# A change to a kernel

A Trainium2 kernel in raw Bass. Each change is traced through the code before it is run; then its result is given, and at the end why.

## The inputs

From the reference program:

~~~python
D_MODEL = 1024
BATCH = 1
SEQ = 512
DEPTH = 2
DEC_BATCH = 8
DEC_SEQ = 1
PAST_LEN = 256
PAGE_SIZE = 128
N_PAGES = PAST_LEN // PAGE_SIZE
HEAD_DIM = 64
W_A = D_MODEL // 2
W_B = D_MODEL - W_A
H_A = W_A // HEAD_DIM
H_B = W_B // HEAD_DIM
H_IDX = 4
D_IDX = 64
TOPK_MAX = 256
D_FF = 4 * D_MODEL
ROPE_THETA = 10000.0
EPS = 1e-6
Q_BLOCK = 128
RET_CHUNK = 128
COL_SIZES = (W_A, W_A, W_A, H_IDX * D_IDX, D_IDX, H_IDX, W_B, W_B, W_B, W_B)
N_IN = sum(COL_SIZES)
kernel_name = "hymba_dsa_retention_decoder_step"
F32 = jnp.float32
_drawn_inputs = setup_inputs
def setup_inputs(seed: int = 0) -> dict:
    key = jax.random.key(seed)
    ks = jax.random.split(key, 20)
    used = DEC_BATCH * N_PAGES
    n_pool = used + max(1, used // 4)
    nrm = jax.random.normal
    def gain(k, shape):
        return 1.0 + 0.05 * nrm(k, shape, F32)
    page_table = jax.random.permutation(ks[0], n_pool)[:used].reshape(DEC_BATCH, N_PAGES).astype(jnp.int32)
    return {
        "x_prompt": nrm(ks[1], (BATCH, SEQ, D_MODEL), F32),
        "x_sample": nrm(ks[2], (DEC_BATCH, DEC_SEQ, D_MODEL), F32),
        "cache_k": nrm(ks[3], (DEPTH, n_pool, PAGE_SIZE, H_A, HEAD_DIM), F32),
        "cache_v": nrm(ks[4], (DEPTH, n_pool, PAGE_SIZE, H_A, HEAD_DIM), F32),
        "cache_kidx": nrm(ks[5], (DEPTH, n_pool, PAGE_SIZE, D_IDX), F32),
        "state_ret": nrm(ks[6], (DEPTH, DEC_BATCH, H_B, HEAD_DIM, HEAD_DIM), F32),
        "page_table": page_table,
        "w_in": nrm(ks[7], (DEPTH, D_MODEL, N_IN), F32) * D_MODEL ** -0.5,
        "w_out": nrm(ks[8], (DEPTH, D_MODEL, D_MODEL), F32) * D_MODEL ** -0.5,
        "g_ret": gain(ks[9], (DEPTH, W_B)),
        "g_mix_pre": gain(ks[10], (DEPTH, D_MODEL)),
        "g_mix_post": gain(ks[11], (DEPTH, D_MODEL)),
        "g_ffn_pre": gain(ks[12], (DEPTH, D_MODEL)),
        "g_ffn_post": gain(ks[13], (DEPTH, D_MODEL)),
        "w_up": nrm(ks[14], (DEPTH, D_MODEL, D_FF), F32) * D_MODEL ** -0.5,
        "w_down": nrm(ks[15], (DEPTH, D_FF, D_MODEL), F32) * D_FF ** -0.5,
    }
def setup_inputs(seed=0):
    import zlib
    import numpy as np
    out = dict(_drawn_inputs(seed))
    spreads = {}
    factors = {}
    for name, (base, spread) in spreads.items():
        noise = np.random.default_rng([zlib.crc32(name.encode()), seed]).standard_normal(out[name].shape)
        drawn = base * np.exp(spread * noise) if base else spread * noise
        out[name] = __import__('jax').numpy.asarray(drawn.astype(out[name].dtype))
    for name, factor in factors.items():
        out[name] = (out[name] * factor).astype(out[name].dtype)
    return out
~~~

## The kernel

This version passes the check below. Parts that the changes do not touch are left out, as marked.

~~~python
import numpy as np
import concourse.bass as bass
from concourse import mybir
from contextlib import ExitStack
F32 = mybir.dt.float32
I32 = mybir.dt.int32
ALU = mybir.AluOpType
ACT = mybir.ActivationFunctionType
AX_X = mybir.AxisListType.X
D = 1024
DEPTH = 2
SEQ = 512
# ... lines 13 to 18 left out
NH = 8
NI = 4
FF = 4 * D
P = 128
# ... lines 23 to 26 left out
NT = SEQ // P
# ... lines 28 to 30 left out
W = 512
# ... lines 32 to 44 left out
P_SLOTS = 4
# ... lines 46 to 48 left out
MARK = -3e38
ATT_SCALE = HD ** -0.5
# ... lines 51 to 136 left out
PER_LAYER = dict(
    proj_done=40, tok_mm=2, tr_mm=19, ts_mm=3, dot_mm=12, sdot_mm=1, wm_mm=1, ssc_mm=1, cache_used=16,
    vrep_mm=1, spt_mm=1, att_mm=32, pt_mm=32, pv_mm=32, as_mm=1, ra_mm=8, su_mm=4, o_mm=4, bt_mm=5, mt_done=16,
    stat_mm=6, st_mm=168, tok_std=6, proj_read=40, tr_read=19, ts_read=3, dot_read=12, srelu_done=1,
    wm_ready=1, sp_exp=2, vrep_ready=2, spt_ready=1, p_exp=32, pt_ready=32, as_read=1, blk_read=4, gate_exp=5,
    gstd_ready=5, bt_read=5, sq_ready=64, wo_read=16, std_ready=6, h_ready=32, p1_ready=24, c11_act=20, f11_ready=16,
    f22_ready=16, f21_ready=16, f12_ready=16, rtok_ready=2, rope_done=25, wx_ready=1, comb_done=12, bias_ready=3,
    ssc_read=1, sbias_ready=1, smx_ready=2, sp_ready=2, om_ready=2, att_read=32, p_ready=32, gate_ready=5,
    kbd_ready=4, attm_ready=8, sbd_ready=4, qtd_ready=3, o_read=5, gvar_ready=5, b_ready=5, sret_ready=1, sopart=1,
    rstd_ready=6, x_ready=32, hn_ready=16, ht_ready=16, u2_ready=24, u3_ready=24, c22_ready=24, c21_ready=24,
    c12_ready=24, ft_ready=64, c11_dve=4, dn_ready=16, knew_done=8, gain_ready=5, osq_ready=5,
    pads_ready=2, sq_used=54, s_ready=96, kidx_in=256, gains_in=32, state_in=16, out_ki=32, out_k=32, out_v=32,
    out_r=48, bounce=64, bounce_o=16, w_slot0=208, w_slot1=208, w_slot2=224, w_slot3=224, c_slot0=128, c_slot1=128,
    c_slot2=128, c_slot3=128)
def item_bank(n):
    return n % 2
def square_first(norm, h, k):
    return [s for s in SQUARES if s[0:2] == (norm, h)][0] == (norm, h, k)
def square_direct(norm, h, k):
    return (norm, h) == (4, 1) and k in (4, 6)
def squares_of(layer):
    return [s for s in SQUARES if s[0] < 5 or layer < DEPTH - 1]
def square_number(layer, norm, h, k):
    order = squares_of(layer)
    n = order.index((norm, h, k)) + 1
    return n, sum(1 for s in order[0:n] if not square_first(*s) and not square_direct(*s))
def counter():
    n = {}
    def up(sem):
        n[sem.num] = n.get(sem.num, 0) + 1
        return n[sem.num]
    return n, up
def build(nc, x, w_idx, w_all, gains, g_first, g_ret, cache_k, cache_v, cache_ki, state, pages, tab_cos, tab_sin,
          dmask, k_decay, q_decay, c_decay, s_gamma, ident, expand, select, diag, causal, sum_parts,
          y, k_out, v_out, ki_out, ret_out, ks_out, vs_out, kis_out, rets_out):
    ctx = ExitStack()
    with ctx:
        def sb(name, shape, dt=F32):
            return ctx.enter_context(nc.sbuf_tensor(name, shape, dt))
        x_feat = sb("x_feat", [P, KD, TOK])
        h_feat = sb("h_feat", [P, KD, TOK])
        mix = sb("mix", [P, KD, TOK])
        wring = [sb(f"wring{i}", [P, UNIT]) for i in range(SLOTS)]
        BIG = 4 * TILES * W + 3 * 4 * SEQ
        FFT, SUM_AT, SUM_SET = (KD + FT) * TOK, BIG + 2368, 1024
        arena = sb("arena", [P, BIG + CSLOTS * 4 * L + 3 * W + 256 + 384 + 512])
        big = arena[:, 0:BIG]
        osb = big[:, 0:KD * TOK].rearrange("p (j n) -> p j n", n=TOK)
        ff = big[:, KD * TOK:(FT + KD) * TOK].rearrange("p (j n) -> p j n", n=TOK)
        TW = 2 * WIDE + SEQ // 2
        def sums_of(a, at, n):
            v = a[:, at:at + n * TW].rearrange("p (j n) -> p j n", n=TW)
            return v[:, :, 0:WIDE], v[:, :, WIDE:2 * WIDE], v[:, :, 2 * WIDE:TW]
        ft2, ft3, ft4 = sums_of(arena, FFT, FT // 2)
        at = [0]
        def part(size, **kw):
            at[0] += size
            return big[:, at[0] - size:at[0]].rearrange("p (t n) -> p t n", **kw)
        kT = part(4 * SEQ, n=SEQ)
        zr = [part(TILES * W, n=W) for _ in range(2)]
        v_tok = part(TILES * W, n=W)
        gate = part(TILES * W, n=W)
        qT = part(4 * SEQ, n=SEQ)
        kbd = part(NT * W, n=W)
        mix_flat = mix.rearrange("p j n -> p (j n)")
        ht2, ht3, ht4 = sums_of(mix_flat, 0, KD // 2)
        p1_more = sb("p1_more", [P, EARLY - P1_SLOTS, WIDE])
        p1_more_flat = p1_more.rearrange("p i n -> p (i n)")
        qiT = kbd[:, 0:2, :]
        kdup = sb("kdup", [P, NT, P])
        wi = sb("wi", [P, TILES, NI])
        causal_bias = sb("causal_bias", [P, P])
        CACHE = CSLOTS * 4 * L
        sel_bias = arena[:, BIG + CACHE + 3 * W:BIG + CACHE + 3 * W + 256 + 384 + 512]
        masks = [causal_bias[:, 0:P], sel_bias[:, 0:256], sel_bias[:, 256:640], sel_bias[:, 640:1152]]
        top8 = sb("top8", [P, 8])
        s_sbw = [sb(f"s_sb{i}", [P, TOK]) for i in range(2)]
        s_sb = [a[:, 0:W] for a in s_sbw]
        p_sbw = [sb(f"p_sb{i}", [P, TOK]) for i in range(2)]
        p_sb = [a[:, 0:W] for a in p_sbw] + [p1_more_flat[:, i * W:(i + 1) * W] for i in range(P_SLOTS - 2)]
        pt_sbw = [sb("pt_sb0", [P, TOK]), sb("pt_sb1", [P, 2 * WIDE])]
        pt_sb = [a[:, 0:W] for a in pt_sbw]
        temps = arena[:, BIG + CACHE:BIG + CACHE + 3 * W]
        sqr = [pt_sbw[1][:, i * WIDE:(i + 1) * WIDE] for i in range(2)]
        attm = temps[:, 0:NH * P].rearrange("p (h n) -> p h n", n=P)
        qTd = temps[:, NH * P:NH * P + 4 * P].rearrange("p (h n) -> p h n", n=P)
        raw = [temps[:, i * W:(i + 1) * W] for i in range(3)]
        rt = p_sb
        s_bd = sb("s_bd", [P, 4, P])
        s_tmp = s_sb[0][:, 0:4 * HD].rearrange("p (h d) -> p h d", d=HD)
        mx = sb("mx", [P, 2]); neg_mx = sb("neg_mx", [P, 2])
        rsum = sb("rsum", [P, 2]); rinv = sb("rinv", [P, 2])
        gn_mu = sb("gn_mu", [P, TILES, NH]); gn_var = sb("gn_var", [P, TILES, NH])
        ssum, std, upd = pt_sbw[0], s_sbw[0], s_sbw[1]
        rstd_post, rstd_ffn = p_sbw[0], sb("rstd_ffn", [P, TOK])
        u2s = [std[:, 0:WIDE], p_sbw[1][:, 0:WIDE]]
        u3s = [upd[:, 0:WIDE], rstd_ffn[:, 0:WIDE]]
        p1s = sb("p1s", [P, P1_SLOTS, WIDE])
        p1_flat = p1s.rearrange("p i n -> p (i n)")
        rope_tmp = osq = rstd_ffn[:, 0:W]
        std_tok = sb("std_tok", [P, TILES])
        rtok = sb("rtok", [P, 3, TILES])
        gate_flat = gate.rearrange("p t n -> p (t n)")
        kit = gate_flat[0:HD, 0:NB * L].rearrange("p (b k) -> p b k", k=L)
        qis = sb("qis", [HD, NB, 32])
        wx = sb("wx", [NB, 2, P]); wm = sb("wm", [P, 2, NB])
        rs = p1_flat[:, 0:2 * L].rearrange("p (g k) -> p g k", k=L)
        works = p1_flat[0:NB, 2 * L:3 * L]; bias_s = p1_flat[0:NB, 3 * L:4 * L]
        tops = sb("tops", [NB, 8])
        qs = sb("qs", [P, NB, P]); kTs = sb("kTs", [P, 4, NB])
        caches = arena[:, BIG:BIG + CACHE]
        cring = [caches[:, i * 4 * L:(i + 1) * 4 * L] for i in range(CSLOTS)]
        st = caches[:, 0:2048]
        ps_s = rs
        mxs = sb("mxs", [P, 2]); nms = sb("nms", [P, 2]); sms = sb("sms", [P, 2]); ris = sb("ris", [P, 2])
        vrep = gate[:, 0:2, :]
        pts = gate[:, 2, :].rearrange("p (i n) -> p i n", n=P)
        qr = sb("qr", [P, 32]); kr = sb("kr", [P, 32]); vr = sb("vr", [P, HD])
        op = sb("op", [P, HD]); op2 = caches[0:NB, 2048:3072].rearrange("p (h j e) -> p h j e", h=NH, j=2); o_s = s_sb[1][0:NB]
        gcol = sb("gcol", [P, 4, KD]); gfirst = sb("gfirst", [P, KD]); gret = sb("gret", [P, W])
        cosT = sb("cosT", [P, TILES, HD]); sinT = sb("sinT", [P, TILES, HD])
        dm = sb("dm", [P, NH, P]); kdec = sb("kdec", [P, NH]); qdec = sb("qdec", [P, 4, P])
        cdec = sb("cdec", [P, 4]); gam = sb("gam", [P, 1])
        idn = sb("idn", [P, P]); exps = sb("exps", [NB, 2, P]); sel = sb("sel", [P, 2, NB])
        dg = sb("dg", [P, NH]); ones = sb("ones", [P, P]); eps = sb("eps", [P, 1])
        pg = sb("pg", [1, NB * NPAGES], I32)
        ps = ctx.enter_context(nc.psum_tensor("ps", [P, 8, 512], F32))
        per_layer = {}
        def sem(name):
            s = ctx.enter_context(nc.semaphore(name))
            if name in PER_LAYER:
                per_layer[s.num] = PER_LAYER[name]
            return s
        const_in = sem("const_in"); tabs_in = sem("tabs_in"); zeroed = sem("zeroed"); y_out = sem("y_out")
        x_in = [sem(f"x_in{i}") for i in range(len(X_CUTS) - 1)]
        gfirst_in = sem("gfirst_in")
        first_w = [sem(f"first_w{i}") for i in range(len(W_CUTS) - 1)]
        pages_in = sem("pages_in")
        first_sq = sem("first_sq")
        first_sum = sem("first_sum")
        first_h = sem("first_h")
        gains_in = sem("gains_in")
        next_w = [sem(f"next_w{i}") for i in range(2)]
        kidx_in = sem("kidx_in")
        state_in = sem("state_in")
        last_upd = sem("last_upd")
        y_mm = sem("y_mm")
        y_read = sem("y_read")
        sq_ready = sem("sq_ready")
        sq_used = sem("sq_used")
        stat_mm = sem("stat_mm")
        std_ready = sem("std_ready")
        rstd_ready = sem("rstd_ready")
        tok_mm = sem("tok_mm")
        tok_std = sem("tok_std")
        rtok_ready = sem("rtok_ready")
        h_ready = sem("h_ready")
        proj_done = sem("proj_done")
        proj_read = sem("proj_read")
        rope_done = sem("rope_done")
        tr_mm = sem("tr_mm")
        tr_read = sem("tr_read")
        ts_mm = sem("ts_mm")
        ts_read = sem("ts_read")
        dot_mm = sem("dot_mm")
        dot_read = sem("dot_read")
        comb_done = sem("comb_done")
        sdot_mm = sem("sdot_mm")
        srelu_done = sem("srelu_done")
        wx_ready = sem("wx_ready")
        wm_mm = sem("wm_mm")
        wm_ready = sem("wm_ready")
        ssc_mm = sem("ssc_mm")
# ... lines 310 to 324 left out
        att_mm = sem("att_mm")
        att_read = sem("att_read")
        p_exp = sem("p_exp")
# ... lines 328 to 380 left out
        dve_step = sem("dve_step")
# ... lines 382 to 401 left out
        def past(s):
            return now[0] * per_layer.get(s.num, 0)
# ... lines 404 to 512 left out
        def _(pe):
# ... lines 514 to 679 left out
            def attend(i):
# ... lines 681 to 695 left out
                if i < NT * NH and i % 2 == 0:
# ... lines 697 to 699 left out
                    else:
                        pe.wait_ge(att_read, past(att_read) + i)
                    for e in range(2):
                        rr = slice(e * HD, (e + 1) * HD)
                        mm(ps[:, 4 + e, 0:(b + 1) * P], qT[rr, h // 2, b * P:(b + 1) * P], kT[rr, h // 2, 0:(b + 1) * P],
                           start=True, stop=True).then_inc(att_mm, 1)
                if 3 <= i < NT * NH + 3:
# ... lines 707 to 712 left out
                    for m in range(j // NH + 1):
                        last = nc.tensor.transpose(ps[:, 2 + j % 2, m * P:(m + 1) * P], p_sb[j % P_SLOTS][:, m * P:(m + 1) * P], idn[:])
# ... lines 715 to 802 left out
            def beside_vb(i, k):
                if i == 0 and k % 2:
                    if k == 1:
                        pe.wait_ge(rope_done, past(rope_done) + 5 * TILES)
                        pe.wait_ge(att_read, past(att_read) + NT * NH)
# ... lines 808 to 942 left out
        def _(act):
# ... lines 944 to 948 left out
            for k in range(KD):
                act.wait_ge(x_in[cut_of(X_CUTS, k)], 16)
                nc.scalar.activation(h_feat[:, k, :], x_feat[:, k, :], ACT.Copy, scale=gfirst[:, k:k + 1]).then_inc(first_h, 1)
# ... lines 952 to 986 left out
                act.wait_ge(tok_mm, past(tok_mm) + h + 1)
                if h == 0:
                    nc.scalar.activation(std_tok[:, 0:2], ps[:, 6, 0:2], ACT.Sqrt, bias=eps[:]).then_inc(tok_std, 1)
                else:
                    nc.scalar.activation(std_tok[:, 2:NT], ps[:, 7, 2:NT], ACT.Sqrt, bias=eps[:]).then_inc(tok_std, 1)
                    for q4 in range(0, P, 32):
                        rr = slice(q4, q4 + NB)
                        nc.scalar.activation(std_tok[rr, NT:TILES], ps[rr, 7, NT:TILES], ACT.Sqrt, bias=eps[rr]).then_inc(tok_std, 1)
            def next_input(h, k):
                act.wait_ge(x_ready, past(x_ready) + (2 + h) * KD + k + 1)
                nc.scalar.activation(h_feat[:, k, HALVES[h]], x_feat[:, k, HALVES[h]], ACT.Copy,
                                     scale=gcol[:, 3, k:k + 1]).then_inc(h_ready, 1)
            def next_square(h, k):
                square(5, h, k, x_feat[:, k, HALVES[h]])
            def normed(norm, h, k, n):
                act.wait_ge(x_ready, past(x_ready) + n)
                nc.scalar.activation(h_feat[:, k, HALVES[h]], x_feat[:, k, HALVES[h]], ACT.Copy,
                                     scale=gcol[:, 1, k:k + 1]).then_inc(h_ready, 1)
                square(norm, h, k, x_feat[:, k, HALVES[h]])
            def evacuate(c, i):
                t = tile_order(c)[i]
                n, r = c * TILES + i, rows(t)
                if (c, i) in ((0, 0), (0, 2)):
                    act.wait_ge(rtok_ready, past(rtok_ready) + (2 if i else 1))
                act.wait_ge(proj_done, past(proj_done) + n + 1)
                if c in (3, 7):
                    dst, sc = v_tok[0:r, t, :], 0
                elif c == 6:
                    dst, sc = gate[0:r, t, :], 0
                else:
                    m = {0: 0, 1: 1, 2: 2, 4: 3, 5: 4}[c] * TILES + t
                    if m >= 3:
                        act.wait_ge(rope_done, past(rope_done) + m - 2)
                    dst, sc = raw[m % 3][0:r, 0:(W if c else W_IDX - NI)], (1 if c == 5 else 0)
                pieces = sample_cols(c) if t == NT else [(0, W if c else W_IDX)]
                for g, (c0, c1) in enumerate(pieces):
                    rr, end = slice(32 * g, 32 * g + r), (W if c else W_IDX - NI)
                    if c1 > end:
                        nc.scalar.activation(wi[0:r, t, :], ps[rr, proj_bank(n), end - c0:c1 - c0], ACT.Copy,
                                             scale=rtok[rr, 2, t:t + 1]).then_inc(act_step, 1)
                        act.wait_ge(act_step, up(act_step))
                        c1 = end
                    done = proj_read if g == len(pieces) - 1 else act_step
                    nc.scalar.activation(dst[:, c0:c1], ps[rr, proj_bank(n), 0:c1 - c0], ACT.Copy,
                                         scale=rtok[rr, sc, t:t + 1]).then_inc(done, 1)
                    act.wait_ge(done, up(done))
                if c == 6:
                    if t >= 3:
                        act.wait_ge(gate_ready, past(gate_ready) + t - 2)
                    elif t == 0:
                        act.wait_ge(rope_done, past(rope_done) + 5 * TILES)
                    nc.scalar.activation(raw[t % 3][0:r], gate[0:r, t, :], ACT.Exp, scale=-1.0).then_inc(gate_exp, 1)
                    act.wait_ge(gate_exp, up(gate_exp))
            def take_groups(dsts):
                for d in dsts:
                    act.wait_ge(tr_mm, counts.get(tr_read.num, 0) + 1)
                    src = ps[:, 4 + (counts.get(tr_read.num, 0) - past(tr_read)) % 2, :]
                    if d is kdup:
                        keys = src[0:HD].rearrange("p (b n) -> p b n", n=P)
                        nc.scalar.activation(kdup[0:HD], keys, ACT.Copy).then_inc(act_step, 1)
                        act.wait_ge(act_step, up(act_step))
                        nc.scalar.activation(kdup[HD:P], keys, ACT.Copy).then_inc(tr_read, 1)
                        act.wait_ge(tr_read, up(tr_read))
                    else:
                        nc.scalar.activation(d, src, ACT.Copy).then_inc(tr_read, 1)
                        act.wait_ge(tr_read, up(tr_read))
            def attend(i):
                if i >= 12 and (i - 12) % NH == 0:
                    block_out((i - 12) // NH)
                if 3 <= i < NT * NH + 3:
                    j = i - 3
                    act.wait_ge(pt_mm, past(pt_mm) + j + 1)
                    if j >= 2:
                        act.wait_ge(pv_mm, past(pv_mm) + j - 1)
                    n = (j // NH + 1) * P
                    nc.scalar.activation(pt_sb[j % 2][:, 0:n], ps[:, 2 + j % 2, 0:n], ACT.Copy).then_inc(pt_ready, 1)
                    act.wait_ge(pt_ready, up(pt_ready))
                if i < NT * NH:
                    n = (i // NH + 1) * P
                    act.wait_ge(att_read, past(att_read) + i + 1)
                    nc.scalar.activation(p_sb[i % P_SLOTS][:, 0:n], s_sb[i % 2][:, 0:n], ACT.Exp,
                                         bias=neg_mx[:, i % 2:i % 2 + 1], scale=ATT_SCALE,
                                         accum_out=rsum[:, i % 2:i % 2 + 1]).then_inc(p_exp, 1)
                    act.wait_ge(p_exp, up(p_exp))
            def block_out(b):
                act.wait_ge(pv_mm, past(pv_mm) + NH * (b + 1))
                nc.scalar.activation(mix[:, 0:4, b * P:(b + 1) * P], ps[:, 6 + b % 2, :].rearrange("p (h n) -> p h n", h=4),
                                     ACT.Copy).then_inc(blk_read, 1)
                act.wait_ge(blk_read, up(blk_read))
            def gn_root(t):
                act.wait_ge(gvar_ready, past(gvar_ready) + t + 1)
                r = rows(t)
                nc.scalar.activation(gn_var[0:r, t, :], gn_var[0:r, t, :], ACT.Sqrt, bias=eps[0:r], scale=1.0 / HD).then_inc(gstd_ready, 1)
                act.wait_ge(gstd_ready, up(gstd_ready))
            def turned(t):
                act.wait_ge(bt_mm, past(bt_mm) + t + 1)
                r = rows(t)
                nc.scalar.activation(mix[:, 4:8, token_cols(t)], ps[:, 3, 0:4 * r].rearrange("p (h n) -> p h n", h=4),
                                     ACT.Copy).then_inc(bt_read, 1)
                act.wait_ge(bt_read, up(bt_read))
            def take_item(n):
                kind, m, h, u = ITEMS[n]
                act.wait_ge(mt_done, past(mt_done) + n + 1)
                bank = ps[:, item_bank(n), 0:span(h)]
                square(2, h, m, bank)
                nc.scalar.activation(osb[:, m, HALVES[h]], bank, ACT.Copy, scale=gcol[:, 0, m:m + 1]).then_inc(wo_read, 1)
                act.wait_ge(wo_read, up(wo_read))
            def keep_p1(q):
                act.wait_ge(st_mm, past(st_mm) + product_number(q, 1))
                if q >= EARLY:
                    act.wait_ge(u3_ready, past(u3_ready) + q - P1_SLOTS + 1)
                nc.scalar.activation(p1_at(q)[:, 0:SEQ // 2], ps[:, BANKS[q]["X"], 0:SEQ // 2], ACT.Copy).then_inc(p1_ready, 1)
                act.wait_ge(p1_ready, up(p1_ready))
            def take_c11(q):
                m, h = quad(q, "11")
                act.wait_ge(st_mm, past(st_mm) + product_number(q, 2))
                src = ps[:, BANKS[q]["X"], 0:SEQ // 2]
                if STAGES[q][0] == "up":
                    f = ff[:, m, HALVES[h]]
                    nc.scalar.activation(f, src, ACT.Relu).then_inc(c11_act, 1)
                    act.wait_ge(c11_act, up(c11_act))
                    nc.scalar.activation(f, f, ACT.Square).then_inc(f11_ready, 1)
                    act.wait_ge(f11_ready, up(f11_ready))
                else:
                    nc.scalar.activation(osb[:, m, HALVES[h]], src, ACT.Copy).then_inc(c11_act, 1)
                    act.wait_ge(c11_act, up(c11_act))
            def relu_square(q, which, summed, done):
                m, h = quad(q, which)
                f = ff[:, m, HALVES[h]]
                act.wait_ge(summed, past(summed) + q + 1)
                nc.scalar.activation(f, f, ACT.Relu).then_inc(act_step, 1)
                act.wait_ge(act_step, up(act_step))
                nc.scalar.activation(f, f, ACT.Square).then_inc(done, 1)
                act.wait_ge(done, up(done))
            def final_square(q, which):
                m, h = quad(q, which)
                act.wait_ge(dn_ready, past(dn_ready) + down_ready(q, which))
                square(4, h, m, osb[:, m, HALVES[h]])
            for l in range(DEPTH):
                now[0] = l
                if l == 0:
                    token_roots(0)
                    token_roots(1)
                    for i in range(2):
                        evacuate(0, i)
                for i in range(2, TILES):
                    evacuate(0, i)
                evacuate(1, 0)
                take_groups([qiT[:, 0, :], qiT[:, 1, :], kdup])
                act.wait_ge(ts_mm, past(ts_mm) + 1)
                nc.scalar.activation(qis[:, :, 0:NI], ps[0:HD, 7, 0:NI * NB].rearrange("p (h b) -> p b h", b=NB), ACT.Copy).then_inc(act_step, 1)
                act.wait_ge(act_step, up(act_step))
                nc.scalar.activation(kit[:, :, PAST], ps[0:HD, 7, NI * NB:(NI + 1) * NB], ACT.Copy).then_inc(ts_read, 1)
                act.wait_ge(ts_read, up(ts_read))
                act.dma_start(ki_out[bass.ds(l, 1)].rearrange("a (t p) n -> p (a t) n", p=P), zr[0][:, 0:NT, NI * HD:(NI + 1) * HD]).then_inc(out_ki, 16)
                act.dma_start(kis_out[bass.ds(l, 1)].rearrange("a p n -> (a p) n"), zr[0][0:NB, NT, NI * HD:(NI + 1) * HD]).then_inc(out_ki, 16)
                for j in range(3 * NI):
                    b = 1 + j // NI
                    act.wait_ge(dot_mm, past(dot_mm) + j + 1)
                    if j >= 2:
                        act.wait_ge(comb_done, past(comb_done) + j - 1)
                    nc.scalar.activation(s_sb[j % 2][:, 0:(b + 1) * P], ps[:, 4 + j % 2, 0:(b + 1) * P], ACT.Relu).then_inc(dot_read, 1)
                    act.wait_ge(dot_read, up(dot_read))
                    if j % 4 == 3:
                        evacuate(1, 1 + j // 4)
# ... lines 1152 to 1179 left out
                for g in range(2):
                    act.wait_ge(smx_ready, past(smx_ready) + g + 1)
                    nc.scalar.activation(ps_s[:, g, :], ps[:, 2 + g, 0:L], ACT.Exp, bias=nms[:, g:g + 1],
                                         scale=ATT_SCALE, accum_out=sms[:, g:g + 1]).then_inc(sp_exp, 1)
# ... lines 1184 to 1339 left out
                    next_input(1, 3)
                    now[0] = l + 1
                    evacuate(0, 0)
                    now[0] = l
                    next_input(1, 4)
                    next_square(1, 1)
                    next_input(1, 5)
                    now[0] = l + 1
                    evacuate(0, 1)
                    now[0] = l
                    next_input(1, 6)
                    next_square(1, 2)
                    next_input(1, 7)
                    for k in range(3, KD):
                        next_square(1, k)
                    now[0] = l + 1
                    token_roots(1)
                    now[0] = l
                act.wait_ge(out_ki, past(out_ki) + 32)
                act.wait_ge(out_r, past(out_r) + 48)
        @block.vector
        def _(dve):
            v = nc.vector
            v.memset(ones[:], 1.0 / D)
            v.memset(eps[:], EPS)
            for k in range(1, KD):
                dve.wait_ge(first_sq, k + 1)
                if k >= 2:
                    dve.wait_ge(first_sum, k - 1)
                v.tensor_tensor(ssum[:], ssum[:], (pt_sbw[1][:, 0:TOK], p_sbw[1])[k % 2][:], ALU.add).then_inc(first_sum, 1)
            dve.wait_ge(first_sum, KD - 1)
            v.memset(std_tok[:], 1.0)
            v.memset(s_bd[:], 0.0)
            v.memset(qis[:], 0.0)
            v.memset(qs[:], 0.0)
            v.memset(wx[:], 0.0)
            dve.drain().then_inc(zeroed, 1)
            dve.wait_ge(zeroed, 1)
            counts, up = counter()
            def inverse(h, dst):
                dve.wait_ge(std_ready, counts.get(rstd_ready.num, 0) + 1)
                v.reciprocal(dst[:, HALVES[h]], std[:, HALVES[h]]).then_inc(rstd_ready, 1)
                dve.wait_ge(rstd_ready, up(rstd_ready))
            def rope(c, i):
                j, nh = {0: 0, 1: 1, 2: 2, 4: 3, 5: 4}[c], (NH if c else NI + 1)
                z, t, r = zr[j % 2], i, rows(i)
                dve.wait_ge(proj_read, past(proj_read) + c * TILES + t + 1)
                a = raw[(j * TILES + t) % 3][0:r, 0:nh * HD].rearrange("p (h d) -> p h d", d=HD)
                zt = z[0:r, t, 0:nh * HD]
                t2 = rope_tmp[0:r, 0:nh * HD].rearrange("p (h d) -> p h d", d=HD)
                cs = cosT[0:r, t:t + 1, :].to_broadcast([r, nh, HD])
                sn = sinT[0:r, t:t + 1, :].to_broadcast([r, nh, HD])
                v.tensor_tensor(zt.rearrange("p (h d) -> p h d", d=HD), a, cs, ALU.mult).then_inc(dve_step, 1)
                dve.wait_ge(dve_step, up(dve_step))
                v.tensor_tensor(t2[:, :, 0:32], a[:, :, 32:64], sn[:, :, 0:32], ALU.mult).then_inc(dve_step, 1)
                dve.wait_ge(dve_step, up(dve_step))
                v.tensor_tensor(t2[:, :, 32:64], a[:, :, 0:32], sn[:, :, 32:64], ALU.mult).then_inc(dve_step, 1)
                dve.wait_ge(dve_step, up(dve_step))
                v.tensor_tensor(zt, zt, rope_tmp[0:r, 0:nh * HD], ALU.add).then_inc(rope_done, 1)
                dve.wait_ge(rope_done, up(rope_done))
            def combine(j):
                b, h = 1 + j // NI, j % NI
                dve.wait_ge(dot_read, past(dot_read) + j + 1)
                r = s_sb[j % 2][:, 0:(b + 1) * P]
                if h == 0:
                    v.tensor_scalar(sc[b], r, wi[:, b, 0:1], None, ALU.mult).then_inc(comb_done, 1)
                    dve.wait_ge(comb_done, up(comb_done))
                else:
                    v.scalar_tensor_tensor(sc[b], r, wi[:, b, h:h + 1], sc[b], ALU.mult, ALU.add).then_inc(comb_done, 1)
                    dve.wait_ge(comb_done, up(comb_done))
                if h == NI - 1:
                    v.tensor_tensor(sc[b][:, b * P:(b + 1) * P], sc[b][:, b * P:(b + 1) * P], causal_bias[:], ALU.add).then_inc(dve_step, 1)
                    dve.wait_ge(dve_step, up(dve_step))
            def select_top(w, t8, rounds):
                for _ in range(rounds):
                    v.max(t8, w).then_inc(dve_step, 1)
                    dve.wait_ge(dve_step, up(dve_step))
                    v.match_replace(w, t8, w, MARK).then_inc(dve_step, 1)
                    dve.wait_ge(dve_step, up(dve_step))
# ... lines 1419 to 1436 stand in the diff
                    dve.wait_ge(p_exp, past(p_exp) + j + 1)
                    v.reciprocal(rinv[:, c:c + 1], rsum[:, c:c + 1]).then_inc(dve_step, 1)
                    dve.wait_ge(dve_step, up(dve_step))
                    p = p_sb[j % P_SLOTS][:, 0:n]
                    v.tensor_scalar(p, p, rinv[:, c:c + 1], None, ALU.mult).then_inc(p_ready, 1)
                    dve.wait_ge(p_ready, up(p_ready))
            def sigmoid(t, part):
                r = rows(t)
                e = raw[t % 3][0:r]
                if part == 0:
                    dve.wait_ge(gate_exp, past(gate_exp) + t + 1)
                    v.tensor_scalar(e, e, 1.0, None, ALU.add).then_inc(dve_step, 1)
                    dve.wait_ge(dve_step, up(dve_step))
                if part < 2:
                    lo = e[:, part * W // 2:(part + 1) * W // 2]
                    v.reciprocal(lo, lo).then_inc(dve_step, 1)
                    dve.wait_ge(dve_step, up(dve_step))
                if part == 2:
                    dve.wait_ge(gain_ready, past(gain_ready) + t + 1)
                    v.tensor_tensor(gate[0:r, t, :], gate[0:r, t, :], e, ALU.mult).then_inc(gate_ready, 1)
                    dve.wait_ge(gate_ready, up(gate_ready))
            def decayed_keys(t):
                v.tensor_tensor(kbd[:, t, :].rearrange("p (h d) -> p h d", d=HD), zr[0][:, t, :].rearrange("p (h d) -> p h d", d=HD),
                                kdec[:].rearrange("p (h o) -> p h o", o=1).to_broadcast([P, NH, HD]), ALU.mult).then_inc(kbd_ready, 1)
                dve.wait_ge(kbd_ready, up(kbd_ready))
            stv = st[:].rearrange("p (d e) -> p d e", e=HD)
            def sample_state(q):
                d8 = slice(8 * q, 8 * q + 8)
                tv = rt[0][:].rearrange("p (d e) -> p d e", e=HD)
                if q == 0:
                    dve.wait_ge(bounce, past(bounce) + 64)
                    dve.wait_ge(state_in, past(state_in) + 16)
                v.tensor_tensor(tv, kr[:, d8].rearrange("p (d o) -> p d o", o=1).to_broadcast([P, 8, HD]),
                                vr[:].rearrange("p (o e) -> p o e", o=1).to_broadcast([P, 8, HD]), ALU.mult).then_inc(dve_step, 1)
                dve.wait_ge(dve_step, up(dve_step))
                sq = st[:, 512 * q:512 * (q + 1)]
                done = sret_ready if q == 3 else dve_step
                v.scalar_tensor_tensor(sq, sq, gam[:], rt[0][:], ALU.mult, ALU.add).then_inc(done, 1)
                dve.wait_ge(done, up(done))
                v.tensor_tensor(tv, stv[:, d8, :], qr[:, d8].rearrange("p (d o) -> p d o", o=1).to_broadcast([P, 8, HD]), ALU.mult).then_inc(dve_step, 1)
                dve.wait_ge(dve_step, up(dve_step))
                dst = op[:] if q == 0 else rt[1][:, 0:HD]
                v.tensor_reduce(dst, rt[0][:].rearrange("p (d e) -> p e d", e=HD), AX_X, ALU.add).then_inc(dve_step, 1)
                dve.wait_ge(dve_step, up(dve_step))
                if q:
                    done = sopart if q == 3 else dve_step
                    v.tensor_tensor(op[:], op[:], rt[1][:, 0:HD], ALU.add).then_inc(done, 1)
                    dve.wait_ge(done, up(done))
            def decay_scores(c):
                for g in range(2):
                    dve.wait_ge(ra_mm, past(ra_mm) + 2 * c + g + 1)
                    if c and g == 0:
                        dve.wait_ge(o_mm, past(o_mm) + c)
                    v.tensor_tensor(attm[:, g:NH:2, :], ps[:, 4 + g, :].rearrange("p (h n) -> p h n", h=4),
                                    dm[:, g:NH:2, :], ALU.mult).then_inc(attm_ready, 1)
                    dve.wait_ge(attm_ready, up(attm_ready))
            def next_state(c):
                dve.wait_ge(su_mm, past(su_mm) + c + 1)
                dve.wait_ge(o_mm, past(o_mm) + c + 1)
                su = ps[:, 2, :].rearrange("p (h n) -> p h n", h=4)
                for e in range(2):
                    rr, cc = slice(HD * e, HD * e + HD), slice(HD * e, HD * e + HD)
                    done = sbd_ready if e else dve_step
                    if c == 0:
                        v.tensor_copy(s_bd[rr, :, cc], su[rr, :, cc]).then_inc(done, 1)
                        dve.wait_ge(done, up(done))
                    else:
                        cd = cdec[:].rearrange("p (h o) -> p h o", o=1).to_broadcast([P, 4, HD])
                        v.tensor_tensor(s_tmp[rr], s_bd[rr, :, cc], cd[rr], ALU.mult).then_inc(dve_step, 1)
                        dve.wait_ge(dve_step, up(dve_step))
                        v.tensor_tensor(s_bd[rr, :, cc], s_tmp[rr], su[rr, :, cc], ALU.add).then_inc(done, 1)
                        dve.wait_ge(done, up(done))
                if c < NT - 1:
                    v.tensor_tensor(qTd[:], qT[:, :, (c + 1) * P:(c + 2) * P], qdec[:], ALU.mult).then_inc(qtd_ready, 1)
                    dve.wait_ge(qtd_ready, up(qtd_ready))
            oc = zr[1]
            def centre(t):
                r = rows(t)
                o = ps[:, 6 + t % 2, :] if t < NT else o_s[:]
                ov = o.rearrange("p (h d) -> p h d", d=HD)
                v.tensor_reduce(gn_mu[0:r, t, :], ov, AX_X, ALU.add).then_inc(dve_step, 1)
                dve.wait_ge(dve_step, up(dve_step))
                v.tensor_scalar(gn_mu[0:r, t, :], gn_mu[0:r, t, :], 1.0 / HD, None, ALU.mult).then_inc(dve_step, 1)
                dve.wait_ge(dve_step, up(dve_step))
# ... lines 1521 to 1523 left out
            def variance(t):
                r = rows(t)
                dve.wait_ge(osq_ready, past(osq_ready) + t + 1)
                v.tensor_reduce(gn_var[0:r, t, :], osq[0:r].rearrange("p (h d) -> p h d", d=HD), AX_X, ALU.add).then_inc(gvar_ready, 1)
                dve.wait_ge(gvar_ready, up(gvar_ready))
            def finish(t):
                r = rows(t)
                dve.wait_ge(gstd_ready, past(gstd_ready) + t + 1)
                v.reciprocal(gn_var[0:r, t, :], gn_var[0:r, t, :]).then_inc(dve_step, 1)
                dve.wait_ge(dve_step, up(dve_step))
                ocv = oc[0:r, t, :].rearrange("p (h d) -> p h d", d=HD)
                v.tensor_tensor(ocv, ocv, gn_var[0:r, t, :].rearrange("p (h o) -> p h o", o=1).to_broadcast([r, NH, HD]), ALU.mult).then_inc(dve_step, 1)
                dve.wait_ge(dve_step, up(dve_step))
                v.tensor_tensor(oc[0:r, t, :], oc[0:r, t, :], gate[0:r, t, :], ALU.mult).then_inc(b_ready, 1)
                dve.wait_ge(b_ready, up(b_ready))
            def update(g, h, k):
                hc = HALVES[h]
                if g == 0:
                    v.tensor_tensor(upd[:, hc], osb[:, k, hc], rstd_post[:, hc], ALU.mult).then_inc(dve_step, 1)
                else:
                    v.scalar_tensor_tensor(upd[:, hc], osb[:, k, hc], gcol[:, g, k:k + 1], rstd_post[:, hc], ALU.mult, ALU.mult).then_inc(dve_step, 1)
                dve.wait_ge(dve_step, up(dve_step))
                v.tensor_tensor(x_feat[:, k, hc], x_feat[:, k, hc], upd[:, hc], ALU.add).then_inc(x_ready, 1)
# ... lines 1547 to 1549 left out
            def normalise(h, k):
                dve.wait_ge(h_ready, past(h_ready) + KD * h + k + 1)
                v.tensor_tensor(h_feat[:, k, HALVES[h]], h_feat[:, k, HALVES[h]], rstd_ffn[:, HALVES[h]], ALU.mult).then_inc(hn_ready, 1)
# ... lines 1553 to 1587 left out
            def second_sum(q):
                dve.wait_ge(st_mm, past(st_mm) + product_number(q, 6))
                dve.wait_ge(p1_ready, past(p1_ready) + q + 1)
                v.tensor_tensor(u2s[q % 2], ps[:, BANKS[q]["Y"], 0:WIDE], p1_at(q), ALU.add).then_inc(u2_ready, 1)
                dve.wait_ge(u2_ready, up(u2_ready))
            def third_sum(q):
                y, p1 = ps[:, BANKS[q]["Y"], 0:WIDE], p1_at(q)
                if adds_up(q):
                    x, bank = place(q, "11"), ps[:, BANKS[q]["X"], 0:SEQ // 2]
                    dve.wait_ge(st_mm, past(st_mm) + product_number(q, 2))
                    v.tensor_tensor(x, x, bank, ALU.add).then_inc(c11_dve, 1)
# ... lines 1599 to 1602 left out
                v.tensor_tensor(u3s[q % 2], y, p1, ALU.add).then_inc(u3_ready, 1)
                dve.wait_ge(u3_ready, up(u3_ready))
                if adds_up(q):
                    for which, u in (("21", u3s[q % 2][:, 0:SEQ // 2]), ("22", u3s[q % 2]), ("12", u2s[q % 2])):
                        o = place(q, which)
                        v.tensor_tensor(o, o, u, ALU.add).then_inc(dve_step, 1)
                        dve.wait_ge(dve_step, up(dve_step))
            def take_c22(q):
                dve.wait_ge(st_mm, past(st_mm) + product_number(q, 5))
                o = place(q, "22")
                v.tensor_tensor(o, o if adds_up(q) else u3s[q % 2], ps[:, BANKS[q]["W"], 0:WIDE], ALU.add).then_inc(c22_ready, 1)
# ... lines 1614 to 1619 left out
            def take_c12(q):
                dve.wait_ge(st_mm, past(st_mm) + product_number(q, 3))
                o = place(q, "12")
                v.tensor_tensor(o, o if adds_up(q) else u2s[q % 2], ps[:, BANKS[q]["W"], 0:WIDE], ALU.add).then_inc(c12_ready, 1)
# ... lines 1624 to 1629 left out
            def token_scales(h):
                dve.wait_ge(tok_std, past(tok_std) + (6 if h else 1))
                ts = slice(2, TILES) if h else slice(0, 2)
                v.reciprocal(rtok[:, 0, ts], std_tok[:, ts]).then_inc(dve_step, 1)
                dve.wait_ge(dve_step, up(dve_step))
                v.tensor_scalar(rtok[:, 1, ts], rtok[:, 0, ts], HD ** -0.5, None, ALU.mult).then_inc(dve_step, 1)
                dve.wait_ge(dve_step, up(dve_step))
                v.tensor_scalar(rtok[:, 2, ts], rtok[:, 0, ts], NI ** -0.5 * HD ** -0.5, None, ALU.mult).then_inc(rtok_ready, 1)
                dve.wait_ge(rtok_ready, up(rtok_ready))
            sc = masks
            for l in range(DEPTH):
# ... lines 1641 to 1654 left out
                v.tensor_tensor(wx[:].rearrange("b g (q h) -> b (g q) h", h=32)[:, :, 0:NI],
                                exps[:].rearrange("b g (q h) -> b (g q) h", h=32)[:, :, 0:NI],
                                wv.to_broadcast([NB, NB, NI]), ALU.mult).then_inc(wx_ready, 1)
# ... lines 1658 to 1676 left out
                v.tensor_scalar(bias_s[:], works[:], MARK, NEG, ALU.not_equal, ALU.mult).then_inc(sbias_ready, 1)
# ... lines 1678 to 1686 left out
                for g in range(2):
# ... lines 1688 to 1690 left out
                    v.tensor_scalar(nms[:, g:g + 1], mxs[:, g:g + 1], -ATT_SCALE, None, ALU.mult).then_inc(smx_ready, 1)
                    dve.wait_ge(smx_ready, up(smx_ready))
                select_top(sc[3], top8[:], 2)
                for g in range(2):
                    dve.wait_ge(sp_exp, past(sp_exp) + g + 1)
                    v.reciprocal(ris[:, g:g + 1], sms[:, g:g + 1]).then_inc(dve_step, 1)
                    dve.wait_ge(dve_step, up(dve_step))
                    v.tensor_scalar(ps_s[:, g, :], ps_s[:, g, :], ris[:, g:g + 1], None, ALU.mult).then_inc(sp_ready, 1)
# ... lines 1699 to 1704 left out
                for g in range(2):
                    dve.wait_ge(cache_used, past(cache_used) + NB + 4 * g + 4)
                    dve.wait_ge(vrep_ready, past(vrep_ready) + g + 1)
                    v.scalar_tensor_tensor(vrep[:, g, :], vrep[:, g, :], ps_s[:, g, PAST:L], ps[:, 2 + g, :],
                                           ALU.mult, ALU.add).then_inc(dve_step, 1)
                    dve.wait_ge(dve_step, up(dve_step))
                    vg = vrep[:, g, :].rearrange("p (h d) -> p h d", d=HD)
                    v.tensor_tensor(vg, vg, dg[:].rearrange("p (h o) -> p h o", o=1).to_broadcast([P, NH, HD]), ALU.mult).then_inc(om_ready, 1)
# ... lines 1713 to 1736 left out
                for c in range(NT):
# ... lines 1738 to 1744 left out
                    if c == 3:
                        dve.wait_ge(bounce_o, past(bounce_o) + 16)
                        v.tensor_tensor(o_s[:].rearrange("b (h e) -> b h e", e=HD), op2[:, :, 0, :], op2[:, :, 1, :], ALU.add).then_inc(dve_step, 1)
# ... lines 1748 to 1818 left out
                for k in range(KD if l == DEPTH - 1 else 0):
                    o = osb[:, k, HALVES[1]]
                    v.scalar_tensor_tensor(o, o, gcol[:, 2, k:k + 1], rstd_post[:, HALVES[1]], ALU.mult, ALU.mult).then_inc(last_upd, 1)
# ... lines 1822 to 1828 left out
        def _(pool):
            pool.wait_ge(zeroed, 1)
            counts, up = counter()
            def centred_squares(t):
# ... lines 1833 to 1836 left out
                nc.gpsimd.tensor_tensor(osq[0:r], zr[1][0:r, t, :], zr[1][0:r, t, :], ALU.mult).then_inc(osq_ready, 1)
                pool.wait_ge(osq_ready, up(osq_ready))
            def add_square(norm, h, k):
# ... lines 1840 to 1842 left out
                if not square_first(norm, h, k):
                    hc = HALVES[h]
                    added = square_number(now[0], norm, h, k)[1]
                    nc.gpsimd.tensor_tensor(ssum[:, hc], ssum[:, hc], sqr[added % 2][:, 0:span(h)], ALU.add).then_inc(sq_used, 1)
                    pool.wait_ge(sq_used, up(sq_used))
            def sum_pair(q, n):
# ... lines 1849 to 1858 left out
                dst, in0, in1, op = {1: (s1, a21, a22, ALU.add), 2: (s2, s1, a11, ALU.subtract),
# ... lines 1860 to 1868 left out
            for l in range(DEPTH):
# ... lines 1870 to 1878 left out
                for t in range(TILES):
                    r = rows(t)
                    pool.wait_ge(gate_exp, past(gate_exp) + t + 1)
                    nc.gpsimd.tensor_tensor(gate[0:r, t, :], gate[0:r, t, :], gret[0:r, :], ALU.mult).then_inc(gain_ready, 1)
# ... lines 1883 to 2002 left out
~~~

## The check

Each version is built for the chip and then run in the instruction-level simulator with its race detector on. The run must end, and the outputs must be finite and agree with the reference within bounds. A version can fail by a data race, a semaphore race, a deadlock, NaN or inf, wrong values, a read of memory that it has not written, or a refusal by the build. The simulator fills memory that was never written with NaN and refuses most reads of bytes that still belong to an earlier tile.

## Change 1, to the kernel above

~~~diff
--- before.py
+++ after.py
@@ -1419,18 +1419,21 @@
             def block_mask(b):
                 v.tensor_scalar(sc[b], sc[b], MARK, NEG, ALU.not_equal, ALU.mult).then_inc(bias_ready, 1)
                 dve.wait_ge(bias_ready, up(bias_ready))
+            def masked_max(i):
+                b, c = i // NH, i % 2
+                n = (b + 1) * P
+                dve.wait_ge(att_mm, past(att_mm) + i + 1)
+                if i >= 2:
+                    dve.wait_ge(p_exp, past(p_exp) + i - 1)
+                v.tensor_tensor_reduce(out=s_sb[c][:, 0:n], in0=ps[:, 4 + c, 0:n], in1=masks[b],
+                                       scale=1.0, scalar=-3e38, op0=ALU.add, op1=ALU.max, accum_out=mx[:, c:c + 1]).then_inc(dve_step, 1)
+                dve.wait_ge(dve_step, up(dve_step))
+                v.tensor_scalar(neg_mx[:, c:c + 1], mx[:, c:c + 1], -ATT_SCALE, None, ALU.mult).then_inc(att_read, 1)
+                dve.wait_ge(att_read, up(att_read))
             def attend(i):
-                if i < NT * NH:
-                    b, c = i // NH, i % 2
-                    n = (b + 1) * P
-                    dve.wait_ge(att_mm, past(att_mm) + i + 1)
-                    if i >= 2:
-                        dve.wait_ge(p_exp, past(p_exp) + i - 1)
-                    v.tensor_tensor_reduce(out=s_sb[c][:, 0:n], in0=ps[:, 4 + c, 0:n], in1=masks[b],
-                                           scale=1.0, scalar=-3e38, op0=ALU.add, op1=ALU.max, accum_out=mx[:, c:c + 1]).then_inc(dve_step, 1)
-                    dve.wait_ge(dve_step, up(dve_step))
-                    v.tensor_scalar(neg_mx[:, c:c + 1], mx[:, c:c + 1], -ATT_SCALE, None, ALU.mult).then_inc(att_read, 1)
-                    dve.wait_ge(att_read, up(att_read))
+                if i < NT * NH and i % 2 == 0:
+                    masked_max(i)
+                    masked_max(i + 1)
                 if 1 <= i <= NT * NH:
                     j = i - 1
                     n, c = (j // NH + 1) * P, j % 2
~~~

### Trace

1. The diff has one hunk, in the Vector engine's program.
   - A new helper `masked_max(i)` holds the old first half of `attend(i)`. It touches PSUM banks 4 and 5, `s_sb[c]`, `masks[b]`, `mx`, `neg_mx`, and the semaphores `att_mm`, `p_exp`, `dve_step`, `att_read`.
   - `attend(i)` now calls `masked_max(i)` and `masked_max(i + 1)` on even `i` and neither on odd `i`.
   - The second half, normalising head `j = i - 1` through `rsum`, `rinv` and `p_sb[j % P_SLOTS]`, keeps its text but now follows two maxima on even trips.

2. Trip counts. `NT * NH` = 4 * 8 = 32.
   - Trip 0 does max 0 and max 1; trip 1 does normalise 0 only; trip 2 does max 2, max 3, normalise 1; trip 3 does normalise 2.
   - Trip 16 does max 16, max 17, normalise 15. Trip 30 does max 30, max 31, normalise 29. Trips 31 and 32 do normalise 30 and 31.
   - `att_read` still rises 32 times per layer and `p_ready` 32 times, so `att_read=32` and `p_ready=32` hold. The block index stays inside a pair, because 8 is even: 30 and 31 both give `b` = 3.

3. Operands. The instruction bodies are unchanged: one PSUM input `ps[:, 4 + c, 0:n]`, one SBUF input `masks[b]`, and `n` at most 512. The helper is defined before its first call and its names `b`, `c`, `n` are local. The normalise half sets its own `n, c` from `j`. Nothing here is refused.

4. Does `masked_max(i + 1)` wait for scores that the tensor engine cannot yet produce? The tensor engine issues both heads of a pair at even `i`: `for e in range(2)` writes banks 4 and 5, each with `.then_inc(att_mm, 1)`. Its printed gate is `pe.wait_ge(att_read, past(att_read) + i)`. At `i` = 2 it needs `att_read` 2, which max 0 and max 1 have given on trip 0. It then raises `att_mm` to 4, and max 3 waits for exactly 4. The branch beside the printed `else` is left out, but the printed gate is met.

5. Does the earlier `p_exp` wait close a cycle? Max 3 waits `p_exp` >= 2, that is exp 1, which needs `att_read` 2 and nothing from normalise 1. For a middle pair, max 17 waits `p_exp` >= 16, that is exp 15 in the scalar engine's trip 15. Before that exp, the engine waits `pt_mm` >= 13, the transpose of head 12. Normalise 12 ran on vector trip 13, before trip 16. `pv_mm` >= 11 concerns older heads. The same trip's `block_out` condition is (15 - 12) % 8 = 3, so it is not called. No printed wait turns back on normalise 15, so no deadlock is seen.

6. PSUM reuse. The scores of heads 2 and 3 overwrite banks 4 and 5 only after `att_read` 2, raised after both reads have completed through `dve_step`. Bank 4 is read by max 2 after the scalar work on it in earlier phases. The paired reads are ordered against the paired writes.

7. Per-head scratch with two slots: `s_sb[c]`, `mx[:, c]`, `neg_mx[:, c]`. Max 3 rewrites slot 1, last read by exp 1. The wait `p_exp` >= 2 precedes it and exp 1 raises `p_exp` to 2 on completion. `mx` is used by the vector engine only, with `dve_step` waits between. These close.

8. `p_sb` has four slots. Exp 5 rewrites slot 1, last used by head 1. The scalar engine's trip 5 first waits `pt_mm` >= 3, so the transposes of heads 0 to 2 are done. This closes.

9. `rsum` has two slots: `rsum = sb("rsum", [P, 2])`. Its writer is the scalar engine's exp, `accum_out=rsum[:, i % 2:i % 2 + 1]`. Its reader is `v.reciprocal(rinv[:, c:c + 1], rsum[:, c:c + 1])`. Slot 1 is written by exp 1, read by normalise 1, written again by exp 3. Question: what orders exp 3 after normalise 1's reciprocal?

10. Before the change, normalise 1 sat on trip 2 and max 3 on trip 3. Exp 3 waits `att_read` >= 4, raised by max 3, and the vector engine waited for `dve_step` after the reciprocal before reaching max 3. So `att_read` 4 also carried the release of `rsum` slot 1. That is an implicit ordering; no separate wait names `rsum`.

11. After the change, trip 2 runs max 2 (`att_read` 3), max 3 (`att_read` 4), and only then `dve.wait_ge(p_exp, past(p_exp) + j + 1)` with `j` = 1 and the reciprocal. `att_read` 4 is raised before the reciprocal is issued, so exp 3 is no longer ordered after it.

12. Does another wait of exp 3 restore the order? In scalar trip 3 the earlier wait is `pt_mm` >= 1, the transpose of head 0. That transpose needs head 0's probabilities, which come from normalise 0 on vector trip 1. The tensor engine's wait in front of the transposes lies in lines 707 to 712, left out; the data it reads, `p_sb[j % P_SLOTS]` with head 0, calls for normalise 0 only. Exp 2 waits `att_read` 3 and, in trip 2, no transpose. Nothing printed links exp 3 to normalise 1.

13. The next pairs repeat it. On trip 4, max 5 raises `att_read` 6, then normalise 3 reads `rsum[:, 1:2]`, while exp 5 writes that column after `att_read` 6 and `pt_mm` 3. On trip 30, normalise 29 reads slot 1 and exp 31 writes it. Slot 0 is safe: normalise 2 on trip 3 precedes max 4 on trip 4, which gates exp 4.

14. Could the timing hide it? The reciprocal touches one column and is next on the vector queue, while exp 3 streams 128 columns per partition, so the values may well survive. The Trainium skill's architecture page says that engines run in parallel and synchronise only through semaphores, so likely timing is not an ordering. A detector of unordered accesses sees a scalar write and a vector read of the same `rsum` bytes.

15. Forecast. Build, counts, semaphores and the two-slot scratch other than `rsum` close. The remaining fault is the lost ordering on `rsum[:, 1:2]` between the reciprocal of head `i - 1` and the exp of head `i + 1`, first at heads 1 and 3 of layer 0. It exists on every schedule as a missing edge; wrong values would need an unlucky overlap and come second. The unseen tensor wait is the one place that could order it. A data race is expected.

Verdict before the run: it fails with a data race (chance of passing: 7 in 100).

### Result

The version failed with a data race.

~~~text
RaceCondition: Single-core race (core 0)
WRITE(rsum) without proper synchronization with prior op READ(rsum) which is DVE instruction #252, but this WRITE is only synchronized with DVE instructions through #251.
Prior Instruction I-9775 : DVE Reciprocal wait:S[p_exp]>=2 out=[dt.float32@rinv_set+1:[[2, 128], [1, 1]]] in=[dt.float32@rsum_set+1:[[2, 128], [1, 1]]]  update:S[dve_step]++1
Current Instruction I-6730 : ACT Activation wait:S[att_read]>=4 out=[dt.float32@p1_more_set+512:[[1056, 128], [1, 128]], dt.float32@rsum_set+1:[[2, 128], [1, 1]]] in=[dt.float32@s_sb1_set:[[520, 128], [1, 128]], dt.float32@neg_mx_set+1:[[2, 128], [1, 1]], 0.125, 0] func=ActivationFunctionType.Exp  update:S[p_exp]++1
~~~

## Trying a fix

Steps 9 to 12 found it: the READ is the reciprocal of head 1 after `p_exp` >= 2, the WRITE is exp 3 after `att_read` >= 4, on `rsum` column 1. Exp `i` needs normalise `i - 2` finished; `p_ready` >= `i - 1` says so without adding SBUF.

~~~diff
--- before.py
+++ after.py
@@ -1064,4 +1064,6 @@
                 if i < NT * NH:
                     n = (i // NH + 1) * P
+                    if i >= 2:
+                        act.wait_ge(p_ready, past(p_ready) + i - 1)
                     act.wait_ge(att_read, past(att_read) + i + 1)
                     nc.scalar.activation(p_sb[i % P_SLOTS][:, 0:n], s_sb[i % 2][:, 0:n], ACT.Exp,
~~~

Each exp from head 2 on now follows the normalise two heads back, whose reciprocal finished before `p_ready` rose. No count changes. That normalise needs only `p_exp` `i - 1`, already raised, and maxima whose scores need older heads, so no cycle appears. The next rise of `p_ready` is ordered after the counted one. The remaining risk is a left-out user of `att_read` 32 that relied on the old order. Chance of passing: 90 in 100.

The patched version passed the check.

The pass confirms that `p_ready` restores the missing order and that the check met no deadlock or second fault; the patched version was not run on a chip. The patch cures the fault and keeps the paired maxima. On even `i` its wait repeats order that `att_read` gives. On odd `i` it also holds the exp for the multiply by `rinv`, an overlap that a semaphore raised by the reciprocal alone would keep.

## Why change 1 failed

A column of `rsum`, picked by `% 2`, may be rewritten only after its reader is done, so some count that the writer waits for, directly or through other waits, has to be raised after that read. `rsum` had no wait of its own. Before the change, each maximum came one trip after the normalise two heads back, so the same `att_read` count also released the column.

The Trainium skill's architecture page calls unsynchronised access to one memory a real hazard. On a chip a late reciprocal would divide head 1 by head 3's sum; whether timing ever allows it is not run.

The trace in hindsight. Steps 10 to 12 decided it, and they hold: the count that gates the exp no longer stands for the reciprocal.

Step 12 leans on the left-out tensor-engine wait before the transposes, and step 4 on the branch beside the printed `else`. The message settles the first, since the exp of head 3 is synchronised only through #251. The patched version still pairs the maxima and completes, which supports steps 4 to 8: no deadlock or other two-slot conflict appeared in the simulator. Step 14's guess that the values may survive stays not run.

To carry over. When a change moves a semaphore's producer ahead of other work on the same engine, list every scratch buffer that the old count released implicitly, and check each one's slot count against the new distance between its reader and its next writer. Where the slots are too few and no other wait orders the next writer after the read, the writer needs such a wait, or the buffer needs more slots.
